# A change to a kernel

A Trainium2 kernel in Tile. Each change is traced through the code before it is run; then its result is given, and at the end why.

## The inputs

From the reference program:

~~~python
D_MODEL = 2048
BATCH = 1
SEQ = 256
DEPTH = 2
CHUNK = 64
Q_BLOCK = 128
D_MIX = D_MODEL
D_POOL = D_MIX // 2
D_DIFF = D_MIX - D_POOL
POOL_WINDOWS = (2, 4, 8, 16)
N_POOL_GROUPS = len(POOL_WINDOWS)
POOL_GROUP_DIM = D_POOL // N_POOL_GROUPS
DIFF_HEADS = 8
DIFF_V_DIM = D_DIFF // DIFF_HEADS
DIFF_QK_DIM = DIFF_V_DIM // 2
D_QK = DIFF_HEADS * 2 * DIFF_QK_DIM
D_IN = 2 * D_POOL + 2 * D_QK + 2 * D_DIFF
ROPE_THETA = 10000.0
EPS = 1e-6
NEG_INF = -1e30
kernel_name = "hybrid_pool_diffattn_sandwich_adaln"
_drawn_inputs = setup_inputs
def setup_inputs(seed: int = 0) -> dict:
    key = jax.random.key(seed)
    ks = jax.random.split(key, 20)
    f32 = jnp.float32
    nrm = lambda k, shape, s: jax.random.normal(k, shape, f32) * s
    x = jax.random.normal(ks[0], (BATCH, SEQ, D_MODEL), f32)
    c = jax.random.normal(ks[1], (BATCH, D_MODEL), f32)
    offset = jax.random.randint(ks[2], (BATCH, 1), 0, 8192, dtype=jnp.int32)
    positions = offset + jnp.arange(SEQ, dtype=jnp.int32)[None, :]
    return {
        "x": x,
        "c": c,
        "positions": positions,
        "w_ada": nrm(ks[3], (DEPTH, D_MODEL, 3 * D_MODEL), 0.1 * D_MODEL ** -0.5),
        "b_ada": nrm(ks[4], (DEPTH, 3 * D_MODEL), 0.01),
        "g_pre": 1.0 + nrm(ks[5], (DEPTH, D_MODEL), 0.02),
        "w_in": nrm(ks[6], (DEPTH, D_MODEL, D_IN), D_MODEL ** -0.5),
        "w_pool": nrm(ks[7], (DEPTH, N_POOL_GROUPS, POOL_GROUP_DIM, POOL_GROUP_DIM), POOL_GROUP_DIM ** -0.5),
        "pool_scale": 1.0 + nrm(ks[8], (DEPTH, D_POOL), 0.02),
        "lambda_q1": nrm(ks[9], (DEPTH, DIFF_QK_DIM), 0.1),
        "lambda_k1": nrm(ks[10], (DEPTH, DIFF_QK_DIM), 0.1),
        "lambda_q2": nrm(ks[11], (DEPTH, DIFF_QK_DIM), 0.1),
        "lambda_k2": nrm(ks[12], (DEPTH, DIFF_QK_DIM), 0.1),
        "subln_g": 1.0 + nrm(ks[13], (DEPTH, DIFF_V_DIM), 0.02),
        "w_out": nrm(ks[14], (DEPTH, D_MIX, D_MODEL), D_MIX ** -0.5),
        "g_post": 1.0 + nrm(ks[15], (DEPTH, D_MODEL), 0.02),
    }
def setup_inputs(seed=0):
    import zlib
    import numpy as np
    out = dict(_drawn_inputs(seed))
    spreads = {}
    factors = {'pool_scale': 3.661, 'lambda_q1': 3.883, 'subln_g': 3.893, 'g_post': 2.684}
    for name, (base, spread) in spreads.items():
        noise = np.random.default_rng([zlib.crc32(name.encode()), seed]).standard_normal(out[name].shape)
        drawn = base * np.exp(spread * noise) if base else spread * noise
        out[name] = __import__('jax').numpy.asarray(drawn.astype(out[name].dtype))
    for name, factor in factors.items():
        out[name] = (out[name] * factor).astype(out[name].dtype)
    return out
~~~

## The kernel

This version passes the check below.

~~~python
import math
from contextlib import ExitStack
import numpy as np
import concourse.bass as bass
import concourse.tile as tile
from concourse import mybir
from concourse._compat import with_exitstack
F32 = mybir.dt.float32
F32R = mybir.dt.float32r
BF16 = mybir.dt.bfloat16
I32 = mybir.dt.int32
AF = mybir.ActivationFunctionType
ALU = mybir.AluOpType
AX = mybir.AxisListType
PSUM = bass.MemoryType.PSUM
DEPTH = 2
S = 256
D = 2048
P = 128
NST = S // P
KT = D // P
NB = 512
H = 8
DQK = 64
HALF = 32
CHUNK = 64
WINDOWS = (2, 4, 8, 16)
EPS = 1e-6
NEG = -1e30
SCALE = 1.0 / math.sqrt(DQK)
LAM_INIT = [0.8 - 0.6 * math.exp(-0.3 * i) for i in range(DEPTH)]
INV_FREQ = (
    1.0, 0.7498942, 0.56234133, 0.4216965, 0.31622776, 0.23713736, 0.17782794, 0.13335215,
    0.1, 0.07498942, 0.056234129, 0.042169649, 0.031622775, 0.023713738, 0.017782794, 0.013335215,
    0.01, 0.0074989423, 0.0056234132, 0.0042169648, 0.0031622779, 0.0023713738, 0.0017782794, 0.0013335215,
    0.001, 0.00074989418, 0.00056234130, 0.00042169649, 0.00031622778, 0.00023713738, 0.00017782794, 0.00013335215,
)
U, GP, Q, K, V, GD = (0, 1), (2, 3), (4, 5), (6, 7), (8, 9), (10, 11)
def _pi_parts():
    hi, lo = 2 * math.pi, 2.4492935982947064e-16
    parts, rem = [], hi
    for _ in range(5):
        q = 2.0 ** (math.floor(math.log2(rem)) - 7)
        p = math.floor(rem / q) * q
        parts.append(p)
        rem -= p
    last = parts[:2] + [(hi - parts[0] - parts[1]) + lo]
    return parts, last
class Unit:
    def __init__(self, w, l, nb, k, first, last, more):
        self.w, self.l, self.nb, self.k = w, l, nb, k
        self.first, self.last, self.more = first, last, more
        self.extras = []
        self.group, self.far = 0, False
class Kern:
    def __init__(self, ctx, tc, a, out):
        self.tc, self.nc, self.a, self.out = tc, tc.nc, a, out
        pool = lambda name, bufs, **kw: ctx.enter_context(tc.tile_pool(name=name, bufs=bufs, **kw))
        self.cp = pool("cp", 1)
        self.sp = pool("sp", 2)
        self.zp = pool("zp", 12)
        self.hp = pool("hp", 9)
        self.rawp = pool("rawp", 4)
        self.wp = pool("wp", 3)
        self.adap = pool("adap", 3)
        self.tp = pool("tp", 4)
        self.pp = pool("pp", 2)
        self.accp = pool("accp", 4, space=PSUM)
        self.psp = pool("psp", 4, space=PSUM)
        self.dp = pool("dp", 2, space=bass.MemoryType.DRAM)
        self.names = 0
        self.live = 0
    def name(self, s):
        self.names += 1
        return f"{s}{self.names}"
    def t(self, pool, shape, tag, dt=F32, **kw):
        return pool.tile(shape, dt, tag=tag, name=self.name(tag), **kw)
    def ps(self):
        self.live += 1
        return self.t(self.psp, [P, 512], "ps")
    def setup(self):
        nc, a, cp = self.nc, self.a, self.cp
        c_row = [self.t(self.adap, [1, D // 2], "ada") for _ in range(2)]
        for i in range(2):
            nc.sync.dma_start(c_row[i], a["c"][:, i * D // 2 : (i + 1) * D // 2])
        self.pos_i = self.t(cp, [P, NST], "posi", I32)
        nc.sync.dma_start(self.pos_i, a["positions"])
        self.invf = self.t(cp, [P, HALF], "invf")
        nc.sync.dma_start(self.invf, a["invf"])
        self.cols = self.t(cp, [P, DEPTH, 80], "cols")
        nc.sync.dma_start(self.cols, a["cols"])
        self.ident = self.t(cp, [P, P], "ident")
        nc.sync.dma_start(self.ident, a["ident"])
        self.ones = self.t(cp, [1, P], "ones")
        nc.vector.memset(self.ones, 1.0)
        self.halfpi = self.t(cp, [P, 1], "halfpi")
        nc.vector.memset(self.halfpi, math.pi / 2)
        self.ind = self.t(cp, [1, P], "ind", BF16)
        nc.vector.memset(self.ind, 0.0)
        nc.vector.memset(self.ind[:, 0:CHUNK], 1.0)
        self.neg = self.t(cp, [1, CHUNK], "neg", BF16)
        nc.vector.memset(self.neg, NEG)
        self.sqj = self.t(cp, [P, NB], "sqj", BF16)
        self.load_x()
        self.cb = self.t(cp, [P, D], "cb")
        for j in range(4):
            b = self.ps()
            nc.tensor.matmul(b, self.ones, c_row[j // 2][0:1, (j % 2) * 512 : (j % 2 + 1) * 512], start=True, stop=True)
            nc.scalar.copy(self.cb[:, j * 512 : (j + 1) * 512], b)
            if j == 2:
                self.xss = self.t(self.sp, [P, NST, 4], "xss")
                for i in range(4):
                    self.square(0, i)
        self.live -= 4
        self.rope_angles()
        self.b1 = self.t(cp, [P, DEPTH, 32], "b1")
        nc.vector.tensor_scalar(self.b1, self.cols[:, :, 16:48], 1.0, None, op0=ALU.add)
        self.mod = [self.t(cp, [P, 2, 48], f"mod{l}") for l in range(DEPTH)]
        self.A = [self.t(cp, [P, KT], f"A{l}") for l in range(DEPTH)]
        self.B = [self.t(cp, [P, KT], f"B{l}") for l in range(DEPTH)]
    def load_x(self):
        self.x = [self.t(self.cp, [P, D], f"x{st}") for st in range(NST)]
        for st in range(NST):
            self.nc.sync.dma_start(self.x[st], self.a["x"][st * P : (st + 1) * P, :])
    def late_setup(self):
        nc, a, cp = self.nc, self.a, self.cp
        self.band = self.t(cp, [P, 4, 272], "band")
        nc.sync.dma_start(self.band, a["band"])
        lam = self.t(self.tp, [P, DEPTH, 4, DQK], "t2")
        nc.sync.dma_start(lam.rearrange("p l v d -> p (l v d)"), a["lam"].partition_broadcast(P))
        for _ in range(self.LAG):
            yield 0
        self.nlam = self.t(cp, [P, DEPTH], "nlam")
        prod = self.t(self.tp, [P, 2 * DEPTH, DQK], "t2")
        for l in range(DEPTH):
            for j in range(2):
                nc.vector.tensor_tensor(prod[:, 2 * l + j, :], lam[:, l, 2 * j, :], lam[:, l, 2 * j + 1, :], op=ALU.mult)
        dots = self.t(self.sp, [P, 2 * DEPTH], "lamdots")
        nc.vector.tensor_reduce(dots, prod, axis=AX.X, op=ALU.add)
        ex = self.t(self.sp, [P, DEPTH, 2], "lamexp")
        nc.scalar.activation(ex.rearrange("p l j -> p (l j)"), dots, AF.Exp)
        for l in range(DEPTH):
            nc.vector.scalar_tensor_tensor(
                self.nlam[:, l : l + 1], ex[:, l, 1:2], LAM_INIT[l], ex[:, l, 0:1], op0=ALU.subtract, op1=ALU.subtract
            )
    def rope_angles(self):
        nc, cp = self.nc, self.cp
        v = nc.vector
        W = NST * HALF
        ft, it = self.t(self.tp, [P, 5, W], "t2"), self.t(self.tp, [P, 2, W], "t2", I32)
        pos = self.t(cp, [P, NST], "posf")
        v.tensor_copy(pos, self.pos_i)
        ang, nf, nh, nl, mag = (ft[:, i, :] for i in range(5))
        ni, hi_i = it[:, 0, :], it[:, 1, :]
        for st in range(NST):
            v.tensor_scalar(ang[:, st * HALF : (st + 1) * HALF], self.invf, pos[:, st : st + 1], None, op0=ALU.mult)
        parts, last = _pi_parts()
        inv = 1.0 / (2 * math.pi)
        sh = 8192.0
        v.tensor_scalar(ni, ang, inv, None, op0=ALU.mult)
        v.tensor_copy(nf, ni)
        v.tensor_scalar(hi_i, nf, 1.0 / sh, None, op0=ALU.mult)
        v.tensor_copy(nh, hi_i)
        v.scalar_tensor_tensor(nl, nh, -sh, nf, op0=ALU.mult, op1=ALU.add)
        terms = [(41000.0 * sh * p, nh, sh * p) for p in parts] + [(sh / 2 * p, nl, p) for p in parts]
        terms.sort(key=lambda z: -z[0])
        for _, n, c in terms:
            v.scalar_tensor_tensor(ang, n, -c, ang, op0=ALU.mult, op1=ALU.add)
        v.tensor_scalar(ni, ang, inv, None, op0=ALU.mult)
        v.tensor_copy(nf, ni)
        for c in last:
            v.scalar_tensor_tensor(ang, nf, -c, ang, op0=ALU.mult, op1=ALU.add)
        v.scalar_tensor_tensor(mag, ang, -1.0, ang, op0=ALU.mult, op1=ALU.max)
        self.mag, self.ang = mag, ang
    def rope_sines(self):
        nc, cp = self.nc, self.cp
        mag, ang = self.mag, self.ang
        self.cos = [self.t(cp, [P, NST, HALF], f"cos{i}") for i in range(2)]
        self.sin = [self.t(cp, [P, NST, 2, HALF], f"sin{i}") for i in range(2)]
        cos, sin = self.cos[1], self.sin[1]
        nc.scalar.activation(cos.rearrange("p s d -> p (s d)"), mag, AF.Sin, bias=self.halfpi, scale=-1.0)
        a3 = ang.rearrange("p (s d) -> p s d", s=NST)
        nc.scalar.activation(sin[:, :, 1, :], a3, AF.Sin)
    def rope_tables(self):
        v, cos, sin = self.nc.vector, self.cos[1], self.sin[1]
        v.tensor_scalar(sin[:, :, 0, :], sin[:, :, 1, :], -1.0, None, op0=ALU.mult)
        v.tensor_scalar(self.cos[0], cos, SCALE, None, op0=ALU.mult)
        v.tensor_scalar(self.sin[0], sin, SCALE, None, op0=ALU.mult)
    def rsqrt(self, ss, n, mul, tag):
        gp = self.nc.gpsimd
        x, h = (self.t(self.sp, [P, n], tag + i) for i in "xh")
        yi = self.t(self.sp, [P, n], tag + "y", I32)
        y = yi.bitcast(F32)
        gp.tensor_scalar(x, ss, mul, EPS, op0=ALU.mult, op1=ALU.add)
        self.guess(yi, x)
        for _ in range(3):
            gp.tensor_tensor(h, y, y, op=ALU.mult)
            gp.tensor_tensor(h, h, x, op=ALU.mult)
            gp.tensor_scalar(h, h, -0.5, 1.5, op0=ALU.mult, op1=ALU.add)
            gp.tensor_tensor(y, y, h, op=ALU.mult)
        return y
    def guess(self, yi, x):
        v = self.nc.vector
        v.tensor_scalar(yi, x.bitcast(I32), 1, None, op0=ALU.logical_shift_right)
        v.tensor_scalar(yi, yi, -1, 0x5F3759DF, op0=ALU.mult, op1=ALU.add)
    def rms(self, parts, tag):
        v = self.nc.vector
        s1, x, u, h = (self.t(self.sp, [P, 1], tag + i) for i in "sxuh")
        yi = self.t(self.sp, [P, 1], tag + "y", I32)
        y = yi.bitcast(F32)
        v.tensor_reduce(s1, parts, axis=AX.X, op=ALU.add)
        yield y
        v.tensor_scalar(x, s1, 1.0 / D, EPS, op0=ALU.mult, op1=ALU.add)
        yield y
        v.tensor_scalar(yi, x.bitcast(I32), 1, None, op0=ALU.logical_shift_right)
        v.tensor_scalar(u, x, -0.5, None, op0=ALU.mult)
        yield y
        v.tensor_scalar(yi, yi, -1, 0x5F3759DF, op0=ALU.mult, op1=ALU.add)
        yield y
        for _ in range(3):
            v.scalar_tensor_tensor(h, y, u, y, op0=ALU.mult, op1=ALU.mult)
            yield y
            v.scalar_tensor_tensor(y, h, 1.5, y, op0=ALU.add, op1=ALU.mult)
            yield y
    def together(self, *gens):
        got, left = [None] * len(gens), list(range(len(gens)))
        while left:
            for i in list(left):
                try:
                    got[i] = next(gens[i])
                except StopIteration:
                    left.remove(i)
        return got
    def split(self, src, shape, hi_tag, lo_tag, pool):
        parts = [self.t(pool, shape, tag, F32R) for tag in (hi_tag, lo_tag)]
        self.split_into(*parts, src)
        return parts
    def split_into(self, hi, lo, src):
        self.nc.scalar.copy(hi, src)
        self.nc.vector.tensor_tensor(lo, src, hi.bitcast(F32), op=ALU.subtract)
    def ada_load(self, lead=False):
        if self.to_load:
            l, nt, i = self.to_load.pop(0)
            w = self.t(self.zp, [P, D // 2], "z") if lead else self.t(self.adap, [P, D // 2], "ada")
            self.nc.sync.dma_start(w, self.a["w_ada"][l, nt][:, i * D // 2 : (i + 1) * D // 2])
            self.loaded.append(w)
    def ada(self, l, nt, i, load=True):
        w = self.loaded.pop(0)
        self.nc.vector.scalar_tensor_tensor(
            w, w, 1.0, self.cb[:, i * D // 2 : (i + 1) * D // 2], op0=ALU.mult, op1=ALU.mult,
            accum_out=self.mod[l][:, i, nt : nt + 1],
        )
        if load:
            self.ada_load()
        if i and 16 <= nt < 32:
            self.ab(l, nt - 16)
            self.made[l] = nt - 15
            kp = (nt - 16) // 2
            if nt % 2 and l == self.l and kp not in self.begun:
                self.side.insert(0, self.begin_h(l, kp))
        if i and nt == 47:
            self.side.insert(0, self.gate(l))
    def ab(self, l, kt):
        v = self.nc.vector
        sl, m = slice(kt, kt + 1), self.mod[l]
        sc = slice(16 + kt, 17 + kt)
        v.scalar_tensor_tensor(self.A[l][:, sl], m[:, 0, sc], m[:, 1, sc], self.b1[:, l, sl], op0=ALU.add, op1=ALU.add)
        v.tensor_tensor(self.A[l][:, sl], self.A[l][:, sl], self.cols[:, l, 48 + kt : 49 + kt], op=ALU.mult)
        v.scalar_tensor_tensor(self.B[l][:, sl], m[:, 0, sl], m[:, 1, sl], self.cols[:, l, sl], op0=ALU.add, op1=ALU.add)
    def gate(self, l):
        nc = self.nc
        col = self.t(self.sp, [P, KT], "gcol")
        nc.vector.tensor_tensor(col, self.mod[l][:, 0, 32:48], self.mod[l][:, 1, 32:48], op=ALU.add)
        nc.vector.tensor_tensor(col, col, self.b1[:, l, 16:32], op=ALU.add)
        nc.vector.tensor_tensor(col, col, self.cols[:, l, 64:80], op=ALU.mult)
        yield 1
        b = self.ps()
        nc.tensor.transpose(b[0:KT, 0:P], col, self.ident)
        yield 0
        row = self.t(self.sp, [KT, P], "grow", bufs=1)
        nc.scalar.copy(row, b[0:KT, 0:P])
        self.live -= 1
        far = self.t(self.dp, [1, D], "gate")
        nc.sync.dma_start(far.rearrange("o (k p) -> (o k) p", p=P), row)
        while len(self.cat) < 4 or not self.pooled >= 4:
            yield 0
        self.G = self.t(self.cp, [P, D], "Gw")
        nc.sync.dma_start(self.G, far.partition_broadcast(P))
        self.G_made = True
    def square(self, st, j):
        self.nc.scalar.activation(
            self.sqj, self.x[st][:, j * 512 : (j + 1) * 512], AF.Square, accum_out=self.xss[:, st, j : j + 1]
        )
    def pre_norm(self):
        s1 = self.t(self.sp, [P, NST], "xs1")
        self.nc.vector.tensor_reduce(s1, self.xss, axis=AX.X, op=ALU.add)
        r = self.rsqrt(s1, NST, 1.0 / D, "xr")
        self.xr = [r[:, st : st + 1] for st in range(NST)]
    def begin_h(self, l, kp, lead=False):
        self.begun.add(kp)
        self.leading += lead
        return self.make_h(l, kp, lead)
    def make_h(self, l, kp, lead=False):
        nc = self.nc
        eng = nc.vector if lead else nc.gpsimd
        xn = self.t(self.tp, [P, NST, S], "t2")
        for st in range(NST):
            eng.tensor_scalar(xn[:, st, :], self.x[st][:, kp * S : (kp + 1) * S], self.xr[st], None, op0=ALU.mult)
        yield 1
        b = self.ps()
        for i in range(2):
            for st in range(NST):
                nc.tensor.transpose(b[:, i * S + st * P : i * S + (st + 1) * P], xn[:, st, i * P : (i + 1) * P], self.ident)
        yield 0
        while self.leading and not lead:
            yield 0
        hf = self.t(self.tp, [P, 2, S], "hf", bufs=2)
        parts = [self.t(self.hp, [P, 2, S], tag, F32R) for tag in ("hhi", "hlo")]
        for i in range(2):
            kt = 2 * kp + i
            while kt >= self.made[l]:
                yield 0
            nc.scalar.activation(
                hf[:, i, :], b[:, i * S : (i + 1) * S], AF.Identity,
                bias=self.B[l][:, kt : kt + 1], scale=self.A[l][:, kt : kt + 1],
            )
            if lead:
                hi, lo = (p[:, i, :] for p in parts)
                nc.scalar.copy(hi, hf[:, i, :])
                yield 0
                nc.vector.tensor_tensor(lo, hf[:, i, :], hi.bitcast(F32), op=ALU.subtract)
        self.live -= 1
        if lead:
            self.leading -= 1
        else:
            self.split_into(*parts, hf)
        self.h[kp] = parts
    def load(self, u):
        u.raw = self.t(self.rawp, [P, 2, NB], "raw")
        self.nc.sync.dma_start(u.raw, self.a[u.w][u.l, u.nb][:, u.k : u.k + 2, :])
    def mm(self, u, acc, sts=range(NST)):
        nc = self.nc
        hi, lo = u.parts
        kw = {"skip_group_check": True} if u.more else {}
        lh, ll = (self.h if u.w == "w_in" else self.cat)[u.k // 2]
        for i in range(2):
            order = [(st, p) for st in sts for p in ((lh, hi), (lh, lo), (ll, hi))]
            if u is self.units[0]:
                order = [(st, p) for p in ((lh, hi), (ll, hi), (lh, lo)) for st in sts]
            f = u.first and i == 0 and not u.more
            e = u.last and i == 1
            seen = {st: 0 for st in sts}
            for st, (a, b) in order:
                seen[st] += 1
                nc.tensor.matmul(
                    acc[st], a[:, i, st * P : (st + 1) * P], b[:, i, :], start=f and seen[st] == 1, stop=e and seen[st] == 3, **kw
                )
    def accs(self):
        return [self.t(self.accp, [P, NB], "acc") for _ in range(NST)]
    DEEP, RAW, ADA = 2, 4, 3
    BANKS = 4
    TURN = 1
    SHARE = True
    LATE, LAG = 40, 6
    START = [1, 2]
    RATE = {(0, 0): 0.92, (0, 1): 0.8, (1, 0): 0.8, (1, 1): 1.0}
    ORDER = [Q[0], GD[0], K[0], GD[1], Q[1], GP[0], K[1], GP[1], V[0], U[0], U[1], V[1]]
    def plan(self):
        extras = []
        for l in range(DEPTH):
            for kt in range(KT):
                extras += [(l, nt, i) for nt in (kt, 16 + kt) for i in range(2)]
            extras += [(l, 32 + nt, i) for nt in range(KT) for i in range(2)]
        self.to_load = list(extras)
        units = []
        lead = []
        credit = 0.0
        kp_at = [[None] * 8 for _ in range(DEPTH)]
        def take(to):
            e = extras.pop(0)
            to.append(e)
            if e[2] and 16 <= e[1] < 32 and e[1] % 2:
                kp_at[e[0]][(e[1] - 16) // 2] = len(units) + 3
        while kp_at[0][self.START[0] - 1] is None:
            take(lead)
        for i in range(8):
            if kp_at[0][i]:
                kp_at[0][i] = 0
        for l in range(DEPTH):
            done, ended, visits = [0] * 12, [], []
            if l:
                kp_at[l] = [None if t is None else 0 for t in kp_at[l]]
            while len(ended) < 12:
                for b in range(12):
                    if done[b] == 8:
                        continue
                    av = sum(1 for t in kp_at[l] if t is not None and t <= len(units))
                    if av <= done[b]:
                        while kp_at[l][done[b]] is None:
                            take(units[-1].extras)
                        av = done[b] + 1
                    for kp in range(done[b], av):
                        u = Unit("w_in", l, b, 2 * kp, kp == done[b], kp == av - 1, done[b] > 0)
                        u.end = av == 8
                        units.append(u)
                        credit += self.RATE[l, 0]
                        while credit >= 1 and extras:
                            take(u.extras)
                            credit -= 1
                    done[b] = av
                    if av == 8:
                        ended.append(b)
            block = dict(zip(ended, self.ORDER))
            for u in units:
                if u.w == "w_in" and u.l == l:
                    u.nb = block[u.nb]
            out = [(nb, 0, 4) for nb in range(4)] + [(nb, 4, 8) for nb in (2, 3, 0, 1)]
            for nb, k0, k1 in out:
                if nb == 2 and k0:
                    while extras and extras[0][0] == l:
                        take(units[-2].extras)
                for kp in range(k0, k1):
                    last = kp == k1 - 1 and (k1 == 8 or nb < 2)
                    u = Unit("w_out", l, nb, 2 * kp, kp == 0 or kp == k0 and nb < 2, last, nb < 2 and k0 > 0)
                    u.end = kp == 7
                    units.append(u)
                    credit += self.RATE[l, 1]
                    if k0 and nb == 1:
                        u.group, u.far = 2 * l + 1, True
                    while credit >= 1 and extras and not u.group:
                        take(u.extras)
                        credit -= 1
            while l + 1 < DEPTH and kp_at[l + 1][self.START[l + 1] - 1] is None:
                take(units[-9].extras)
        for l in range(1, DEPTH):
            i = next(i for i, u in enumerate(units) if u.l == l)
            for u in units[i : i + 4]:
                u.group = 2 * l
            for u in units[i + 3 : i + 4 + self.DEEP]:
                u.far = True
        return lead, units
    def run(self):
        lead, self.units = self.plan()
        self.loaded, self.side = [], []
        self.made, self.leading = [0] * DEPTH, 0
        self.at, self.needs, self.pairs, self.turning, self.pools = 0, {}, 0, False, False
        self.setup()
        self.begin_layer(0)
        for i in range(len(lead)):
            if i == len(lead) - 1:
                self.load(self.units[0])
            self.ada_load(True)
        for i in range(1, self.RAW):
            self.load(self.units[i])
            if i <= self.ADA:
                self.ada_load()
        for i, e in enumerate(lead):
            if i == 1:
                for j in range(4):
                    self.square(1, j)
                self.pre_norm()
                self.rope_sines()
            if i == 3:
                for kp in range(self.START[0]):
                    self.side.append(self.begin_h(0, kp, True))
            self.ada(*e, load=False)
            self.advance()
            if i == 4:
                self.rope_tables()
            if i == len(lead) - 2:
                self.nc.scalar.copy(*self.begin_split(0))
        self.end_split(0)
        while self.side:
            self.advance()
        for i in range(1, self.DEEP):
            self.split_unit(i)
        for l in range(DEPTH):
            self.layer(l)
    def split_unit(self, i):
        if i < len(self.units):
            self.nc.scalar.copy(*self.begin_split(i))
            self.end_split(i)
    def begin_split(self, i):
        u = self.units[i]
        where = [(self.zp, "z")] * 2 if u.far else [(self.wp, "whi"), (self.wp, "wlo")]
        u.parts = [self.t(pool, [P, 2, NB], tag, F32R) for pool, tag in where]
        return u.parts[0], u.raw
    def end_split(self, i):
        u = self.units[i]
        self.nc.vector.tensor_tensor(u.parts[1], u.raw, u.parts[0].bitcast(F32), op=ALU.subtract)
        if i + self.RAW < len(self.units):
            self.load(self.units[i + self.RAW])
    def advance(self):
        for g in list(self.side):
            if g not in self.needs:
                self.step(g)
            while g in self.needs and self.live + abs(self.needs[g]) <= self.BANKS:
                self.step(g)
                if self.needs.get(g, 0) >= 0:
                    break
    def step(self, g):
        try:
            self.needs[g] = next(g)
        except StopIteration:
            self.needs.pop(g, None)
            self.side.remove(g)
    def drain(self, cond):
        while not cond():
            self.advance()
    def slot(self):
        i = self.at
        u = self.units[i]
        self.start(i)
        nxt = self.units[i + 1] if i + 1 < len(self.units) else None
        if nxt and u.last and nxt.first and nxt.w == u.w and nxt.l == u.l and nxt.more:
            self.preload(i + 1)
        self.mm(u, self.acc[u.w, u.nb])
        self.at += 1
        self.over(u)
    def start(self, i):
        u = self.units[i]
        self.split_unit(i + self.DEEP)
        if self.after:
            self.after.pop(0)()
        if u.first and (u.w, u.nb) not in self.acc:
            self.preload(i)
    def over(self, u):
        if u.last:
            self.after.append(lambda: (self.end_visit if u.w == "w_in" else self.end_out)(u))
    def group(self):
        us = [u for u in self.units[self.at :] if u.group == self.units[self.at].group]
        for u in us:
            self.start(self.at)
            self.mm(u, self.acc[u.w, u.nb], [0])
            self.at += 1
        yield
        for u in us:
            self.mm(u, self.acc[u.w, u.nb], [1])
        yield us
    def beside(self, u):
        self.advance()
        for e in u.extras:
            self.ada(*e)
    def preload(self, i):
        u = self.units[i]
        self.acc[u.w, u.nb] = acc = self.accs()
        if u.more:
            z = self.z if u.w == "w_in" else self.y
            for st in range(NST):
                if st and u.last and self.SHARE:
                    self.nc.vector.tensor_copy(acc[st], z[u.nb][:, st, :])
                else:
                    self.nc.scalar.copy(acc[st], z[u.nb][:, st, :])
    def begin_layer(self, l):
        self.l = l
        self.h, self.begun = {}, set()
        self.load_small(l)
        self.done, self.turned, self.pooled = set(), set(), 0
        self.z, self.y, self.acc, self.after = {}, {}, {}, []
        self.cat = {}
        self.G_made = False
        self.n = 0
    def layer(self, l):
        while self.units[self.at].w == "w_in":
            u = self.units[self.at]
            self.drain(lambda: u.k // 2 in self.h)
            self.slot()
            self.beside(u)
            self.n += 1
            if self.n == self.LATE and l == 0:
                self.side.append(self.late_setup())
            if self.n == self.LATE + 8:
                self.side.append(self.load_pool_weights(l))
        while self.after:
            self.after.pop(0)()
        self.tail(l)
    def end_visit(self, u):
        nc, nb = self.nc, u.nb
        acc = self.acc.pop(("w_in", nb))
        if u.k // 2 == 0 or nb not in self.z:
            self.z[nb] = self.t(self.zp, [P, NST, NB], "z")
        z = self.z[nb]
        if u.end and nb in Q + K:
            self.rope(nb, acc)
        else:
            for st in range(NST):
                nc.scalar.activation(z[:, st, :], acc[st], AF.Silu if nb in GP + GD and u.end else AF.Copy)
        if u.end:
            self.done.add(nb)
            self.finished(u.l, nb)
    def load_small(self, l):
        nc = self.nc
        self.wps = self.t(self.cp, [P, 8, S], "Gw")
        self.subln = self.t(self.cp, [P, P], "subln")
    def load_pool_weights(self, l):
        nc = self.nc
        nc.sync.dma_start(self.subln, self.a["subln_g"][l : l + 1, :].partition_broadcast(P))
        nc.sync.dma_start(self.wps, self.a["w_pool"][l])
        wp = self.wps.rearrange("p (g c) d -> p g c d", g=4)
        pss = []
        for g in (0, 2):
            pss.append(self.t(self.tp, [P, 2, S], "t2"))
            nc.sync.dma_start(
                pss[-1].rearrange("p g d -> p (g d)"), self.a["pool_scale"][l : l + 1, g * S : (g + 2) * S].partition_broadcast(P)
            )
        for _ in range(self.LAG):
            yield 0
        nc.gpsimd.tensor_scalar(self.subln, self.subln, 1.0 - LAM_INIT[l], None, op0=ALU.mult)
        for g in (0, 2):
            for ct in range(2):
                w = wp[:, g : g + 2, ct, :]
                nc.gpsimd.tensor_tensor(w, w, pss[g // 2], op=ALU.mult)
            yield 0
    def finished(self, l, nb):
        if nb in GD:
            z = self.z[nb]
            for st in range(NST):
                zz = z[:, st, :].rearrange("p (h d) -> p h d", h=4)
                self.nc.gpsimd.tensor_tensor(zz, zz, self.subln.unsqueeze(1).to_broadcast([P, 4, P]), op=ALU.mult)
        for b in range(2):
            if nb in (U[b], GP[b]) and {U[b], GP[b]} <= self.done:
                self.side += [self.pool_group(l, 2 * b), self.pool_group(l, 2 * b + 1)]
            if nb in (Q[b], K[b], V[b], GD[b]) and {Q[b], K[b], V[b], GD[b]} <= self.done:
                self.side += [self.heads(l, 2 * b), self.heads(l, 2 * b + 1)]
    def rope(self, nb, acc):
        nc, v = self.nc, self.nc.vector
        z = self.z[nb]
        self.drain(lambda: not self.turning)
        self.turning = True
        rot = []
        cos, sin = (x[0 if nb in Q else 1] for x in (self.cos, self.sin))
        for st in range(NST):
            zz = acc[st].rearrange("p (g e d) -> p g e d", e=2, d=HALF)
            t1 = self.t(self.tp, [P, 8, 2, HALF], "rt", bufs=3)
            t2 = self.t(self.tp, [P, 8, 2, HALF], "rt", bufs=3)
            cosb = cos[:, st, :].unsqueeze(1).to_broadcast([P, 16, HALF])
            v.tensor_tensor(t1.rearrange("p g e d -> p (g e) d"), zz.rearrange("p g e d -> p (g e) d"), cosb, op=ALU.mult)
            for e in range(2):
                sb = sin[:, st, e, :].unsqueeze(1).to_broadcast([P, 8, HALF])
                v.tensor_tensor(t2[:, :, e, :], zz[:, :, 1 - e, :], sb, op=ALU.mult)
            v.tensor_tensor(t1, t1, t2, op=ALU.add)
            rot.append(t1.rearrange("p g e d -> p (g e d)"))
        def turn():
            for _ in range(self.TURN):
                yield 0
            for st in range(NST):
                yield 1
                b = self.ps()
                for h in range(4):
                    nc.tensor.transpose(b[:, h * P : (h + 1) * P], rot[st][:, h * P : (h + 1) * P], self.ident)
                yield 0
                nc.scalar.copy(z[:, st, :], b)
                self.live -= 1
            self.turning = False
            self.turned.add(nb)
        self.side.insert(0, turn())
    def heads(self, l, hp):
        nc, v, gp = self.nc, self.nc.vector, self.nc.gpsimd
        blk, h0 = hp // 2, 2 * (hp % 2)
        qT, kT, vz, gz = (self.z[i[blk]] for i in (Q, K, V, GD))
        sm = lambda tag, n, dt=F32: self.t(self.sp, [P, n], tag, dt)
        nm, s, rs = sm("nm", 8), sm("s", 8), sm("rs", 8)
        while self.pairs >= 2 or not {Q[blk], K[blk]} <= self.turned:
            yield 0
        self.pairs += 1
        p, bank = [], {}
        for h in range(2):
            yield -2 if h else 2
            c = slice((h0 + h) * P, (h0 + h + 1) * P)
            for m in range(2):
                bank[h, m] = b = self.ps()
                r = slice(m * DQK, (m + 1) * DQK)
                for t, o in ((0, b[:, 0:P]), (1, b[:, P : 3 * P])):
                    nk = (t + 1) * P
                    nc.tensor.matmul(o, qT[r, t, c], kT[r, 0 : t + 1, c], start=True, stop=False)
                    nc.tensor.matmul(o[:, nk - CHUNK : nk], self.ind, self.neg, start=False, stop=True)
            yield 0
            p0 = self.t(self.tp, [P, 2, P], "t1")
            p1 = self.t(self.tp, [P, 2, S], "t2")
            p.append((p0, p1))
            for m in range(2):
                b = bank[h, m]
                parts = ((0, b[:, 0:P]), (1, b[:, P : 3 * P]))
                e = [slice(4 * h + 2 * t + m, 4 * h + 2 * t + m + 1) for t in range(2)]
                for t, o in parts:
                    v.tensor_reduce(nm[:, e[t]], o, axis=AX.X, op=ALU.max, negate=True)
                for t, o in parts:
                    nc.scalar.activation(p[h][t][:, m, :], o, AF.Exp, bias=nm[:, e[t]], accum_out=s[:, e[t]])
                self.live -= 1
        v.reciprocal(rs, s)
        s2 = s.rearrange("p (j m) -> p j m", m=2)
        r2 = rs.rearrange("p (j m) -> p j m", m=2)
        co = sm("co", 4)
        v.scalar_tensor_tensor(co, s2[:, :, 0], self.nlam[:, l : l + 1], r2[:, :, 1], op0=ALU.mult, op1=ALU.mult)
        for h in range(2):
            for t in range(2):
                q = p[h][t]
                a = co[:, 2 * h + t : 2 * h + t + 1]
                v.scalar_tensor_tensor(q[:, 0, :], q[:, 1, :], a, q[:, 0, :], op0=ALU.mult, op1=ALU.add)
        yield 2
        bt = [self.ps() for _ in range(2)]
        for h in range(2):
            for t in range(2):
                for j in range(t + 1):
                    nc.tensor.transpose(bt[h][:, (t + j) * P : (t + j + 1) * P], p[h][t][:, 0, j * P : (j + 1) * P], self.ident)
        self.pairs -= 1
        yield 0
        av = self.ps()
        for h in range(2):
            aT = self.t(self.pp, [P, 3, P], "aT")
            nc.scalar.copy(aT.rearrange("p i q -> p (i q)"), bt[h][:, 0 : 3 * P])
            self.live -= 1
            hs = slice((h0 + h) * P, (h0 + h + 1) * P)
            o = av[:, 2 * h * P : (2 * h + 1) * P]
            nc.tensor.matmul(o, aT[:, 0, :], vz[:, 0, hs], start=True, stop=True)
            o = av[:, (2 * h + 1) * P : (2 * h + 2) * P]
            nc.tensor.matmul(o, aT[:, 1, :], vz[:, 0, hs], start=True, stop=False)
            nc.tensor.matmul(o, aT[:, 2, :], vz[:, 1, hs], start=False, stop=True)
        yield 0
        ss = sm("ass", 4)
        for i in range(4):
            nc.scalar.activation(
                self.sqj[:, i * P : (i + 1) * P], av[:, i * P : (i + 1) * P], AF.Square, scale=rs[:, 2 * i : 2 * i + 1],
                accum_out=ss[:, i : i + 1],
            )
        yf = self.rsqrt(ss, 4, 1.0 / P, "ar")
        f = sm("af", 4)
        gp.tensor_tensor(f, yf, r2[:, :, 0], op=ALU.mult)
        yield 0
        yield 0
        for i in range(4):
            h, t = i // 2, i % 2
            g = gz[:, t, (h0 + h) * P : (h0 + h + 1) * P]
            v.scalar_tensor_tensor(g, av[:, i * P : (i + 1) * P], f[:, i : i + 1], g, op0=ALU.mult, op1=ALU.mult)
        self.live -= 1
        yield from self.make_cat(gz, h0, 4 + hp)
    def make_cat(self, z, c0, kp):
        nc = self.nc
        yield 1
        b = self.ps()
        for i in range(2):
            for st in range(NST):
                nc.tensor.transpose(
                    b[:, i * S + st * P : i * S + (st + 1) * P], z[:, st, (c0 + i) * P : (c0 + i + 1) * P], self.ident
                )
        yield 0
        self.live -= 1
        self.cat[kp] = self.split(b.rearrange("p (i s) -> p i s", i=2), [P, 2, S], "hhi", "hlo", self.hp)
    def pool_group(self, l, g):
        nc = self.nc
        half, gg = g // 2, g % 2
        u, gp = self.z[U[half]], self.z[GP[half]]
        yield 1
        b = self.ps()
        for ct in range(2):
            c = slice((2 * gg + ct) * P, (2 * gg + ct + 1) * P)
            o = b[:, ct * S : (ct + 1) * S]
            bd = self.band[:, g, :]
            nc.tensor.matmul(o[:, P:S], u[:, 1, c], bd[:, P : 2 * P], start=True, stop=False)
            nc.tensor.matmul(o[:, P : P + 16], u[:, 0, c], bd[:, 2 * P : 2 * P + 16], start=False, stop=True)
            nc.tensor.matmul(o[:, 0:P], u[:, 0, c], bd[:, 0:P], start=True, stop=True)
        yield 0
        while self.pools:
            yield 0
        self.pools = True
        pt = self.t(self.tp, [P, 2, S], "hf", bufs=2)
        nc.scalar.copy(pt.rearrange("p c s -> p (c s)"), b)
        self.live -= 1
        yield 1
        m = self.ps()
        for st in range(NST):
            for ct in range(2):
                nc.tensor.matmul(
                    m[:, st * S : (st + 1) * S], pt[:, ct, st * P : (st + 1) * P], self.wps[:, 2 * g + ct, :],
                    start=ct == 0, stop=ct == 1,
                )
        self.pools = False
        self.pooled += 1
        yield 0
        zz = gp[:, :, gg * S : (gg + 1) * S]
        nc.vector.tensor_tensor(zz, m.rearrange("p (t d) -> p t d", t=2), zz, op=ALU.mult)
        self.live -= 1
        yield from self.make_cat(gp, 2 * gg, g)
    def end_out(self, u):
        acc = self.acc.pop(("w_out", u.nb))
        self.y[u.nb] = self.t(self.zp, [P, NST, NB], "z")
        for st in range(NST):
            if u.end:
                self.end_y(u.nb, acc, st)
            else:
                self.nc.scalar.copy(self.y[u.nb][:, st, :], acc[st])
    def end_y(self, nb, acc, st):
        nc = self.nc
        nc.scalar.activation(self.sqj, acc[st], AF.Square, accum_out=self.yss[:, st, nb : nb + 1])
        nc.vector.tensor_tensor(self.y[nb][:, st, :], acc[st], self.G[:, nb * NB : (nb + 1) * NB], op=ALU.mult)
    def residual(self, l, st, y, r, blocks):
        nc = self.nc
        for nb in blocks:
            c = slice(nb * NB, (nb + 1) * NB)
            nc.vector.scalar_tensor_tensor(self.x[st][:, c], y[nb][:, st, :], r, self.x[st][:, c], op0=ALU.mult, op1=ALU.add)
            if l == DEPTH - 1:
                nc.sync.dma_start(self.out[st * P : (st + 1) * P, c], self.x[st][:, c])
            else:
                self.square(st, nb)
    def half_h(self, l, st):
        nc, v = self.nc, self.nc.vector
        xn, b = {}, {}
        for kp in self.lead:
            xn[kp] = self.t(self.tp, [P, S], "t1")
            v.tensor_scalar(xn[kp], self.x[st][:, kp * S : (kp + 1) * S], self.xr[st], None, op0=ALU.mult)
        for kp in self.lead:
            b[kp] = self.ps()
            for i in range(2):
                nc.tensor.transpose(b[kp][:, i * P : (i + 1) * P], xn[kp][:, i * P : (i + 1) * P], self.ident)
        yield
        for kp in self.lead:
            hf = self.t(self.tp, [P, 2, P], "t1")
            for i in range(2):
                kt = 2 * kp + i
                nc.scalar.activation(
                    hf[:, i, :], b[kp][:, i * P : (i + 1) * P], AF.Identity,
                    bias=self.B[l][:, kt : kt + 1], scale=self.A[l][:, kt : kt + 1],
                )
            self.live -= 1
            self.split_into(*(p[:, :, st * P : (st + 1) * P] for p in self.h[kp]), hf)
        yield
    def tail(self, l):
        self.yss = self.t(self.sp, [P, NST, 4], "yss")
        while not self.units[self.at].group:
            u = self.units[self.at]
            self.drain(lambda: u.k // 2 in self.cat)
            if u.end:
                self.drain(lambda: self.G_made)
            self.slot()
            self.beside(u)
        self.turn_over(l)
    def turn_over(self, l):
        more = l + 1 < DEPTH
        y, nb, yss = self.y, self.units[self.at].nb, self.yss
        g = self.group()
        next(g)
        acc = self.acc["w_out", nb]
        y[nb] = self.t(self.zp, [P, NST, NB], "z")
        self.end_y(nb, acc, 0)
        next(g)
        self.xss = self.t(self.sp, [P, NST, 4], "xss")
        order = [2, 3, 0, 1]
        (r,) = self.together(self.rms(yss[:, 0, :], "ya"))
        self.residual(l, 0, y, r, order)
        self.end_y(nb, acc, 1)
        if not more:
            (r,) = self.together(self.rms(yss[:, 1, :], "yb"))
            self.residual(l, 1, y, r, order)
            return
        r, x0 = self.together(self.rms(yss[:, 1, :], "yb"), self.rms(self.xss[:, 0, :], "xa"))
        self.begin_layer(l + 1)
        l += 1
        us = [u for u in self.units[self.at :] if u.group == 2 * l]
        self.lead = sorted({u.k // 2 for u in us})
        self.begun.update(self.lead)
        for kp in self.lead:
            self.h[kp] = [self.t(self.hp, [P, 2, S], tag, F32R) for tag in ("hhi", "hlo")]
        self.xr = [x0, None]
        half = self.half_h(l, 0)
        next(half)
        self.residual(l - 1, 1, y, r, order[:1])
        next(half)
        g = self.group()
        next(g)
        self.residual(l - 1, 1, y, r, order[1:])
        (self.xr[1],) = self.together(self.rms(self.xss[:, 1, :], "xb"))
        half = self.half_h(l, 1)
        next(half)
        next(half)
        us = next(g)
        for kp in range(self.made[l] // 2):
            if kp not in self.begun:
                self.side.append(self.begin_h(l, kp))
        for u in us:
            self.over(u)
            self.beside(u)
        self.n += len(us)
@with_exitstack
def tile_trunk(ctx: ExitStack, tc: tile.TileContext, a, out):
    ctx.enter_context(tc.manual_schedule())
    Kern(ctx, tc, a, out).run()
def _constants():
    s = np.arange(S)
    band = np.zeros((4, S, S), np.float32)
    for g, w in enumerate(WINDOWS):
        d = s[None, :] - s[:, None]
        cnt = np.minimum(s + 1, w).astype(np.float32)
        band[g] = np.where((d >= 0) & (d < w), np.float32(1) / cnt[None, :], np.float32(0)) - np.eye(S, dtype=np.float32)
    blocks = np.concatenate([band[:, :P, :P], band[:, P:, P:], band[:, :P, P : P + 16]], axis=2)
    return {
        "invf": np.broadcast_to(np.array(INV_FREQ, np.float32), (P, HALF)),
        "ident": np.eye(P, dtype=np.float32),
        "band": blocks.transpose(1, 0, 2),
    }
def kernel(**inputs):
    import concourse.bacc as bacc
    from concourse.bass_utils import run_bass_kernel_spmd
    i = {k: np.asarray(v) for k, v in inputs.items()}
    cols = lambda v: v.reshape(DEPTH, -1, P).transpose(2, 0, 1)
    host = {
        "x": i["x"].reshape(S, D),
        "c": i["c"].reshape(1, D),
        "positions": i["positions"].reshape(NST, P).T,
        "cols": np.concatenate([cols(i["b_ada"]), cols(i["g_pre"]), cols(i["g_post"])], axis=2),
        "lam": np.stack([i[k] for k in ("lambda_q1", "lambda_k1", "lambda_q2", "lambda_k2")], axis=1).reshape(1, -1),
        "subln_g": i["subln_g"],
        "pool_scale": i["pool_scale"],
        "w_ada": i["w_ada"].transpose(0, 2, 1).reshape(DEPTH, 48, P, D),
        "w_in": i["w_in"].reshape(DEPTH, KT, P, 12, NB).transpose(0, 3, 2, 1, 4),
        "w_out": i["w_out"].reshape(DEPTH, KT, P, 4, NB).transpose(0, 3, 2, 1, 4),
        "w_pool": i["w_pool"].reshape(DEPTH, 4, 2, P, S).transpose(0, 3, 1, 2, 4).reshape(DEPTH, P, 8, S),
        **_constants(),
    }
    host = {k: np.ascontiguousarray(v) for k, v in host.items()}
    nc = bacc.Bacc("TRN2", target_bir_lowering=False, num_devices=1)
    arrays, args = {}, {}
    for k, v in host.items():
        arrays[f"in_{k}"] = v
        args[k] = nc.dram_tensor(f"in_{k}", v.shape, mybir.dt.from_np(v.dtype), kind="ExternalInput").ap()
    out = nc.dram_tensor("out_0", (S, D), F32, kind="ExternalOutput").ap()
    with tile.TileContext(nc) as tc:
        tile_trunk(tc, args, out)
    r = run_bass_kernel_spmd(nc, [arrays], core_ids=[0])
    return np.asarray(r.results[0]["out_0"]).reshape(1, S, D)
~~~

## The check

Each version is built for the chip and then run in the instruction-level simulator with its race detector on. The run must end, and the outputs must be finite and agree with the reference within bounds. A version can fail by a data race, a semaphore race, a deadlock, NaN or inf, wrong values, a read of memory that it has not written, or a refusal by the build. The simulator fills memory that was never written with NaN and refuses most reads of bytes that still belong to an earlier tile. Tile gives a tile its slot at its first write; tiles of one tag take their slots in the order in which the code first writes them, while other ready work may be reordered; a deadlock over slots is found when the kernel is built. The race detector takes semaphore waits and drains, with what follows from them, as order. Queue order serves between TensorE's matmuls and transposes, except in the row-tile case below; on another engine it does not order a compute instruction's write after an earlier compute instruction's read, whatever the distance. It also counts as data races, when nothing orders them, two engines on one PSUM bank and 32-partition quadrant, reads included; two matmuls from different row tiles of one tiling mode into one bank and quadrant; and two Pool instructions in which different Q7 cores both read or both write the same 16 partitions, the cores being counted from each operand's start partition. A wait on an engine's compute instruction covers its earlier compute instructions. Most reads of SBUF or PSUM bytes last written under another tensor's name are refused, padding included.

## Change 1, to the kernel above

~~~diff
--- before.py
+++ after.py
@@ -51,7 +51,7 @@
         self.w, self.l, self.nb, self.k = w, l, nb, k
         self.first, self.last, self.more = first, last, more
         self.extras = []
-        self.group, self.far = 0, False
+        self.group, self.far, self.deep, self.quiet = 0, False, None, False
 class Kern:
     def __init__(self, ctx, tc, a, out):
         self.tc, self.nc, self.a, self.out = tc, tc.nc, a, out
@@ -222,14 +222,16 @@
             yield y
             v.scalar_tensor_tensor(y, h, 1.5, y, op0=ALU.add, op1=ALU.mult)
             yield y
-    def together(self, *gens):
-        got, left = [None] * len(gens), list(range(len(gens)))
+    def together(self, *gens, lag=0):
+        got, left, turn = [None] * len(gens), list(range(len(gens))), 0
         while left:
             for i in list(left):
-                try:
-                    got[i] = next(gens[i])
-                except StopIteration:
-                    left.remove(i)
+                if turn >= i * lag:
+                    try:
+                        got[i] = next(gens[i])
+                    except StopIteration:
+                        left.remove(i)
+            turn += 1
         return got
     def split(self, src, shape, hi_tag, lo_tag, pool):
         parts = [self.t(pool, shape, tag, F32R) for tag in (hi_tag, lo_tag)]
@@ -362,6 +364,7 @@
     TURN = 1
     SHARE = True
     LATE, LAG = 40, 6
+    QUIET = 1
     START = [1, 2]
     RATE = {(0, 0): 0.92, (0, 1): 0.8, (1, 0): 0.8, (1, 1): 1.0}
     ORDER = [Q[0], GD[0], K[0], GD[1], Q[1], GP[0], K[1], GP[1], V[0], U[0], U[1], V[1]]
@@ -404,7 +407,7 @@
                         u.end = av == 8
                         units.append(u)
                         credit += self.RATE[l, 0]
-                        while credit >= 1 and extras:
+                        while credit >= 1 and extras and len(u.extras) < 2:
                             take(u.extras)
                             credit -= 1
                     done[b] = av
@@ -427,7 +430,8 @@
                     credit += self.RATE[l, 1]
                     if k0 and nb == 1:
                         u.group, u.far = 2 * l + 1, True
-                    while credit >= 1 and extras and not u.group:
+                    u.quiet = k0 == 4 and (nb == 1 or nb == 0 and kp >= 4 + self.QUIET)
+                    while credit >= 1 and extras and not u.quiet and len(u.extras) < 2:
                         take(u.extras)
                         credit -= 1
             while l + 1 < DEPTH and kp_at[l + 1][self.START[l + 1] - 1] is None:
@@ -436,8 +440,12 @@
             i = next(i for i, u in enumerate(units) if u.l == l)
             for u in units[i : i + 4]:
                 u.group = 2 * l
-            for u in units[i + 3 : i + 4 + self.DEEP]:
-                u.far = True
+            units[i + 3].far = True
+            units[i + 2].deep, units[i + 3].deep = 1, 0
+        for i, u in enumerate(units):
+            if u.far and units[i - 1].w == "w_out" and not units[i - 1].far:
+                for j in range(4):
+                    units[i - 4 + j].deep = 3 + j
         return lead, units
     def run(self):
         lead, self.units = self.plan()
@@ -472,14 +480,13 @@
         self.end_split(0)
         while self.side:
             self.advance()
-        for i in range(1, self.DEEP):
-            self.split_unit(i)
+        self.split_to(self.DEEP - 1)
         for l in range(DEPTH):
             self.layer(l)
-    def split_unit(self, i):
-        if i < len(self.units):
-            self.nc.scalar.copy(*self.begin_split(i))
-            self.end_split(i)
+    def split_to(self, i):
+        while self.cut <= min(i, len(self.units) - 1):
+            self.nc.scalar.copy(*self.begin_split(self.cut))
+            self.end_split(self.cut)
     def begin_split(self, i):
         u = self.units[i]
         where = [(self.zp, "z")] * 2 if u.far else [(self.wp, "whi"), (self.wp, "wlo")]
@@ -487,6 +494,7 @@
         return u.parts[0], u.raw
     def end_split(self, i):
         u = self.units[i]
+        self.cut = i + 1
         self.nc.vector.tensor_tensor(u.parts[1], u.raw, u.parts[0].bitcast(F32), op=ALU.subtract)
         if i + self.RAW < len(self.units):
             self.load(self.units[i + self.RAW])
@@ -519,7 +527,7 @@
         self.over(u)
     def start(self, i):
         u = self.units[i]
-        self.split_unit(i + self.DEEP)
+        self.split_to(i + (self.DEEP if u.deep is None else u.deep))
         if self.after:
             self.after.pop(0)()
         if u.first and (u.w, u.nb) not in self.acc:
@@ -852,7 +860,7 @@
             (r,) = self.together(self.rms(yss[:, 1, :], "yb"))
             self.residual(l, 1, y, r, order)
             return
-        r, x0 = self.together(self.rms(yss[:, 1, :], "yb"), self.rms(self.xss[:, 0, :], "xa"))
+        x0, r = self.together(self.rms(self.xss[:, 0, :], "xa"), self.rms(yss[:, 1, :], "yb"), lag=4)
         self.begin_layer(l + 1)
         l += 1
         us = [u for u in self.units[self.at :] if u.group == 2 * l]
@@ -863,11 +871,11 @@
         self.xr = [x0, None]
         half = self.half_h(l, 0)
         next(half)
-        self.residual(l - 1, 1, y, r, order[:1])
+        self.residual(l - 1, 1, y, r, order[:2])
         next(half)
+        self.residual(l - 1, 1, y, r, order[2:])
         g = self.group()
         next(g)
-        self.residual(l - 1, 1, y, r, order[1:])
         (self.xr[1],) = self.together(self.rms(self.xss[:, 1, :], "xb"))
         half = self.half_h(l, 1)
         next(half)
@@ -876,6 +884,7 @@
         for kp in range(self.made[l] // 2):
             if kp not in self.begun:
                 self.side.append(self.begin_h(l, kp))
+        self.split_to(self.at - 1 + self.DEEP)
         for u in us:
             self.over(u)
             self.beside(u)
~~~

### Trace

1. Diff, hunk by hunk.
   - `Unit` gains `deep=None` and `quiet=False`.
   - `together` gains `lag`; generator i is stepped only from turn i*lag.
   - `QUIET = 1` is added.
   - In `plan`, `w_in` and `w_out` units take extras only while `len(u.extras) < 2`. Quiet units (nb 1 with k0=4, nb 0 with kp>=5) take none.
   - `far` (pool `zp`, tag "z", 12 slots) now covers only unit i+3 of the second layer's group. `deep` is set there and on the four units before each `w_out` group.
   - `split_unit` becomes `split_to` with counter `self.cut`. It touches tags whi and wlo (3 slots each), z and raw (4 slots). `end_split` sets `cut`, and `start` uses `deep`.
   - `turn_over` changes the rms order, the place of the residuals, and adds a `split_to` after the group.

2. Who writes `self.cut` before its first read? `run` calls `begin_split(0)` and `end_split(0)`, and the latter sets `cut = 1`. Only then does `split_to(self.DEEP - 1)` read it and split unit 1. Unit 0 always has a lead item at index `len(lead)-2`, since there are 8. Closed by `self.cut = i + 1`.

3. Plan, layer 0. The lead takes 8 extras, leaving 88 of layer 0. The 96 `w_in` units at 0.92 give 88.32 credits, so 88 are taken. Credit stays below 2, so the cap never bites. In `w_out`, units 96..127, the quiet ones are 121, 122, 123 and 124..127. The other 25 give 20 + 0.32, so 20 extras of layer 1 are taken. 16 are needed for `kp_at[1][1]`, so kp 0 and 1 are available at unit 128, and `made[1]` is 5. Credit carried is 0.32 + 25.6 - 20 = 5.92.

4. Plan, layer 1. Unit 128 takes 2 (22), and unit 129 takes 2 (24), which sets kp 2 at 130+3 = 133. Visits are b0: 128,129; b1: 130,131; b2 at length 132 sees two kps: 132,133; b3 at 134 sees three. The group of four therefore uses kp 0 and 1 only, both built by `half_h`. Does `drain` ever wait for an h whose extras come later? Kp 2 is complete after `beside` of unit 129 and first needed at 136. Forced takes go to `units[-1]`, which precedes the reader. The 76 remaining extras end near unit 216, before `w_out` at 224, so `gate(1)` gets its input. Closed.

5. Deep values. The loop finds unit 124 (far, predecessor non-far `w_out`) and sets 120..123 to 3,4,5,6. `start(120)` splits through 123, `start(121)` through 125, `start(122)` through 127, `start(123)` through 129. Unit 252 is treated likewise, bounded by `len(self.units) - 1`.

6. Suspicion: at `start(120)`, units 120, 121, 122 and 123 all want whi and wlo, with three slots. The write of 123 comes in the code before `self.mm` of 120, whose reads free the slot. Is that a cycle?
   - The matmuls of 120 need their parts (already split), `cat[4]` (made earlier), and the accumulators. Those were preloaded inside `slot()` of unit 119, because 120 is `first` and `more`; the copies precede the split of 123 on ScalarE.
   - TensorE work before them depends on ScalarE and VectorE work emitted earlier still.
   - So the copy of 123 waits for matmul 120, and matmul 120 waits for nothing behind that copy. The VectorE subtraction waits the same way. `load(127)` takes the raw slot freed by that subtraction.
   
   Other ready work may go ahead while a slot is awaited, so this is a stall and no cycle. The printed lines do not show how `manual_schedule` treats such a wait; some risk stays.

7. Later wp use. At `start(123)` units 128 and 129 go to wp beside 123: three slots, with 121 and 122 already read. In the first group `start(124..127)` asks for at most 129, already cut. In the second group `start(128)` splits 130 into the slot of 123; `start(129)` splits 131, which is far. Deep 1 on 130 and 0 on 131 ask for 131 only. Thus 128, 129 and 130 hold wp through both passes. Only after `us = next(g)` does `self.split_to(self.at - 1 + self.DEEP)` split 132 and 133. `start(132)` then splits 134. Closed.

8. Slots of z. By 121 every cat exists, so all `w_in` blocks are read. The far units 124..127 hold 8. Beside them stand y[2], y[3] and the partial y[1], making 11. The partial y[1] is read by `preload(124)` in slot 123. Then the new y[0] and new y[1] bring 8+4 = 12, exactly the pool. Unit 131's two tiles come after the first group's second pass, which frees 8. Closed.

9. Raw. Each `end_split(i)` loads i+4 after reading raw i, so four are live at most, also when two or three splits run together.

10. `together(xa, yb, lag=4)`: xa starts at turn 0 and yb at turn 4, both in `left` until StopIteration. Results are unpacked as `x0, r`, matching the new order. `self.xss[:, 0, :]` is complete from `residual(l, 0, ...)`. Single-generator calls have i*lag = 0. Tags "xa" and "ya"/"yb" are distinct.

11. Moved residuals. `order[:2]` and `order[2:]` cover all four blocks before `self.group()`. `xss[:, 1, :]` is therefore full before the "xb" rms, and x[1] is complete before `half_h(l, 1)`. The first pass uses only st 0: `mm(..., [0])` reads columns 0..127 of h, written by `half_h(l, 0)`. The y tiles are all read before unit 131 takes z slots. No wait is lost.

12. PSUM. The second group opens two visits, four accumulator banks; nb 0 and nb 1 of `w_out` were read by `end_y`. After it, `self.after` holds two entries. `start(132)` pops b0's, then preloads b2 into freed banks. `start(133)` pops b1's. `start(134)` opens b3. The two-unit b2 visit keeps this balanced. Nothing new puts two engines into one bank without a dependency, since Tile tracks the same tiles.

13. Extras of two per unit: `ada` pops one loaded tile, then loads one, so the three "ada" slots and the order of `to_load` hold. No group-1 unit has extras. The extras of group-2 units run in `beside` afterwards.

14. Weighing: no value, index or order fault is found. The riskiest access is the write of unit 123's parts with three wp slots occupied. It closes because `self.mm(u, ...)` of unit 120 depends on nothing behind that write. A refusal over slots is the remaining possibility. The forecast is a pass.

Verdict before the run: it passes the check (chance of passing: 80 in 100).

### Result

The version passed the check.

## Why change 1 passed

A near version deadlocked:

~~~text
DeadlockException: Deadlock detected!
Tile whi927_4192 (needed by I-4194, InstTensorCopy from kernel.py::488) is waiting for a slot of tag 'whi' of pool 'wp' (bufs=3); all of that tag's slots are held by whi879_3981, whi882_3987, whi917_4158.
Tile raw929_4196 (needed by I-4197, InstDMACopy from kernel.py::342) is waiting for a slot of tag 'raw' of pool 'rawp' (bufs=4); all of that tag's slots are held by raw881_3985, raw884_3991, raw919_4162, raw924_4176.
If the tiles on a line above must be live at the same time, raise bufs= for their tag or give some of them another tag.
  line 935, in kernel: with tile.TileContext(nc) as tc:
~~~

From that version to this one:

~~~diff
--- before.py
+++ after.py
@@ -52,5 +52,5 @@
         self.first, self.last, self.more = first, last, more
         self.extras = []
-        self.group, self.far, self.deep, self.quiet = 0, False, 0, False
+        self.group, self.far, self.deep, self.quiet = 0, False, None, False
 class Kern:
     def __init__(self, ctx, tc, a, out):
@@ -442,5 +442,5 @@
                 u.group = 2 * l
             units[i + 3].far = True
-            units[i + 2].deep = units[i + 3].deep = 1
+            units[i + 2].deep, units[i + 3].deep = 1, 0
         for i, u in enumerate(units):
             if u.far and units[i - 1].w == "w_out" and not units[i - 1].far:
@@ -528,5 +528,5 @@
     def start(self, i):
         u = self.units[i]
-        self.split_to(i + (u.deep or self.DEEP))
+        self.split_to(i + (self.DEEP if u.deep is None else u.deep))
         if self.after:
             self.after.pop(0)()
~~~

The place most easily broken is the second layer's opening group, units 128 to 131. `group` runs `self.mm(u, ..., [0])` over all four, and only later `self.mm(u, ..., [1])`, so the `whi`/`wlo` parts of 128, 129 and 130 stay live across both passes and fill `wp`'s three slots. Unit 131 is `far` and sits in `zp`.

In the near version `units[i + 3].deep` was 1, so `start(131)` called `split_to(132)`. Counting `name()` calls gives whi879 and whi882 for 128 and 129, whi917 for 130, z922/z923 for 131, acc925/acc926, then whi927 for 132. That is exactly the waiter and the three holders. raw929 is the load for unit 136; its slot frees only once 132 is split.

The holders are freed by the second pass, which needs `half_h(l, 1)`. That has ScalarE activations and copies written after the blocked InstTensorCopy; that this order closes the cycle is likely, as the message names no pair.

Now `units[i + 3].deep` is 0, and `self.DEEP if u.deep is None else u.deep` honours it. The old `u.deep or self.DEEP` would have turned 0 into 2 (not run). `split_to(131)` does nothing, and 132 and 133 are split after `us = next(g)`. The slot rule comes from the code and the message.

On a chip. No chip run of this version is shown, and a pass in the simulator leaves that open.

The trace in hindsight. The forecast was right. Step 7 decided it: deep 0 on unit 131 asks for 131 only, 128 to 130 hold `wp` through both passes, and 132 waits until after the group. Recounted: 88 and 20 extras, 5.92 credits carried, `deep` 3, 4, 5, 6 on 120 to 123, and 12 z tiles at the peak. Step 14 ranked unit 123's split as the riskiest access; the near run shows the tighter edge was unit 132's. Step 6's doubt about `manual_schedule` is settled for the build: waiting on `wp` for unit 123 finds no cycle. Its remark that other ready work may go ahead is not what makes that safe: in the near version nothing written later got past the waiting split of 132 to free the slots. What holds is that the matmuls of 120 need nothing written after the split of 123. Step 7 did not say why an earlier split of 132 would close one.

To carry over. When, under `manual_schedule`, a look-ahead allocates from a pool whose tiles are held across a two-pass group, count the slots held between the passes and check that no split past them is written before work on the same engine that the second pass needs. Where 0 is a legal look-ahead, check that the default test does not swallow it, as `or` does.
